# Rescheduling of the conv block's input stage: early weight halves, depthwise tap quotas, wide copies and start of the MLP modulation

A Trainium2 kernel in Tile, reviewed for correctness before it was run.

## The reference

~~~python
import jax
import jax.numpy as jnp
from jax import lax
import numpy as np
D_MODEL = 2048
BATCH = 1
SEQ = 256
DEPTH = 1
N_MIXERS = 3
N_HEADS = 16
HEAD_DIM = D_MODEL // N_HEADS
D_FF = 4 * D_MODEL
CONV_WIDTH = 31
MOBA_BLOCK = 256
MOBA_TOPK = 3
MOBA_Q_CHUNK = 16
FOX_Q_BLOCK = 128
NORM_EPS = 1e-6
NEG_INF = -1e30
LAYER_MIXERS = tuple(i % N_MIXERS for i in range(DEPTH))
N_CONV = LAYER_MIXERS.count(0)
N_MOBA = LAYER_MIXERS.count(1)
N_FOX = LAYER_MIXERS.count(2)
kernel_name = 'hybrid_conv_moba_fox_decoder'
def _rms_norm(x, g):
    xf = x.astype(jnp.float32)
    y = xf * lax.rsqrt(jnp.mean(xf * xf, axis=-1, keepdims=True) + NORM_EPS)
    return (y * g.astype(jnp.float32)).astype(x.dtype)
def _layer_norm(x, g, b):
    xf = x.astype(jnp.float32)
    mu = jnp.mean(xf, axis=-1, keepdims=True)
    var = jnp.mean(jnp.square(xf - mu), axis=-1, keepdims=True)
    y = (xf - mu) * lax.rsqrt(var + NORM_EPS)
    return (y * g.astype(jnp.float32) + b.astype(jnp.float32)).astype(x.dtype)
def _split_heads(z):
    b, s, _ = z.shape
    return z.reshape(b, s, N_HEADS, HEAD_DIM).transpose(0, 2, 1, 3)
def _merge_blocks(o):
    nb, b, h, q, d = o.shape
    return o.transpose(1, 0, 3, 2, 4).reshape(b, nb * q, h * d)
def _conv_mixer(h, w_in, b_in, dw_w, dw_b, ln_g, ln_b, w_out, b_out):
    u = h @ w_in + b_in
    a, gt = jnp.split(u, 2, axis=-1)
    u = a * jax.nn.sigmoid(gt)
    u = lax.conv_general_dilated(
        u, dw_w[:, None, :].astype(u.dtype), window_strides=(1,),
        padding=[(CONV_WIDTH - 1, 0)],
        dimension_numbers=('NWC', 'WIO', 'NWC'),
        feature_group_count=D_MODEL) + dw_b
    u = jax.nn.silu(_layer_norm(u, ln_g, ln_b))
    return u @ w_out + b_out
def _moba_mixer(h, w_qkv, q_g, k_g, w_o):
    b, s, _ = h.shape
    q, k, v = jnp.split(h @ w_qkv, 3, axis=-1)
    q = _rms_norm(_split_heads(q), q_g)
    k = _rms_norm(_split_heads(k), k_g)
    v = _split_heads(v)
    nb = -(-s // MOBA_BLOCK)
    pad = nb * MOBA_BLOCK - s
    kp = jnp.pad(k, ((0, 0), (0, 0), (0, pad), (0, 0)))
    vp = jnp.pad(v, ((0, 0), (0, 0), (0, pad), (0, 0)))
    kb = kp.reshape(b, N_HEADS, nb, MOBA_BLOCK, HEAD_DIM)
    vb = vp.reshape(b, N_HEADS, nb, MOBA_BLOCK, HEAD_DIM)
    kmean = jnp.mean(kb, axis=3)
    topk = min(MOBA_TOPK, nb)
    scale = HEAD_DIM ** -0.5
    n_chunks = s // MOBA_Q_CHUNK
    qc = q.reshape(b, N_HEADS, n_chunks, MOBA_Q_CHUNK, HEAD_DIM).transpose(2, 0, 1, 3, 4)
    blk_ids = jnp.arange(nb)
    gather = jax.vmap(jax.vmap(lambda kk, ii: kk[ii]))
    def chunk(args):
        ci, qi = args
        t0 = ci * MOBA_Q_CHUNK
        cur = t0 // MOBA_BLOCK
        gate = jnp.einsum('bhqd,bhnd->bhqn', qi, kmean).astype(jnp.float32)
        gate = jnp.where(blk_ids < cur, gate, NEG_INF)
        _, sel = lax.top_k(gate, topk)
        valid = sel < cur
        k_sel = gather(kb, sel)
        v_sel = gather(vb, sel)
        s_sel = jnp.einsum('bhqd,bhqkjd->bhqkj', qi, k_sel).astype(jnp.float32) * scale
        s_sel = jnp.where(valid[..., None], s_sel, NEG_INF)
        s_sel = s_sel.reshape(b, N_HEADS, MOBA_Q_CHUNK, topk * MOBA_BLOCK)
        k_own = lax.dynamic_slice_in_dim(kp, cur * MOBA_BLOCK, MOBA_BLOCK, axis=2)
        v_own = lax.dynamic_slice_in_dim(vp, cur * MOBA_BLOCK, MOBA_BLOCK, axis=2)
        s_own = jnp.einsum('bhqd,bhjd->bhqj', qi, k_own).astype(jnp.float32) * scale
        t_pos = t0 + jnp.arange(MOBA_Q_CHUNK)
        s_pos = cur * MOBA_BLOCK + jnp.arange(MOBA_BLOCK)
        s_own = jnp.where(s_pos[None, :] <= t_pos[:, None], s_own, NEG_INF)
        p = jax.nn.softmax(jnp.concatenate([s_sel, s_own], axis=-1), axis=-1)
        p_sel = p[..., :topk * MOBA_BLOCK].reshape(b, N_HEADS, MOBA_Q_CHUNK, topk, MOBA_BLOCK)
        p_own = p[..., topk * MOBA_BLOCK:]
        o = jnp.einsum('bhqkj,bhqkjd->bhqd', p_sel.astype(v.dtype), v_sel)
        o = o + jnp.einsum('bhqj,bhjd->bhqd', p_own.astype(v.dtype), v_own)
        return o
    o = lax.map(chunk, (jnp.arange(n_chunks), qc))
    return _merge_blocks(o) @ w_o
def _fox_mixer(h, w_in, b_f, q_g, k_g, w_o):
    b, s, _ = h.shape
    proj = h @ w_in
    d = D_MODEL
    q = _rms_norm(_split_heads(proj[..., :d]), q_g)
    k = _rms_norm(_split_heads(proj[..., d:2 * d]), k_g)
    v = _split_heads(proj[..., 2 * d:3 * d])
    g_out = proj[..., 3 * d:4 * d]
    log_f = jax.nn.log_sigmoid((proj[..., 4 * d:] + b_f).astype(jnp.float32))
    cum = jnp.cumsum(log_f, axis=1).transpose(0, 2, 1)
    scale = HEAD_DIM ** -0.5
    nqb = s // FOX_Q_BLOCK
    qb = q.reshape(b, N_HEADS, nqb, FOX_Q_BLOCK, HEAD_DIM).transpose(2, 0, 1, 3, 4)
    cq = cum.reshape(b, N_HEADS, nqb, FOX_Q_BLOCK).transpose(2, 0, 1, 3)
    s_pos = jnp.arange(s)
    def block(args):
        bi, qi, ci = args
        t_pos = bi * FOX_Q_BLOCK + jnp.arange(FOX_Q_BLOCK)
        logits = jnp.einsum('bhqd,bhsd->bhqs', qi, k).astype(jnp.float32) * scale
        logits = logits + (ci[..., :, None] - cum[:, :, None, :])
        logits = jnp.where(s_pos[None, :] <= t_pos[:, None], logits, NEG_INF)
        p = jax.nn.softmax(logits, axis=-1)
        return jnp.einsum('bhqs,bhsd->bhqd', p.astype(v.dtype), v)
    o = _merge_blocks(lax.map(block, (jnp.arange(nqb), qb, cq)))
    o = o * jax.nn.sigmoid(g_out)
    return o @ w_o
def _normal(k, shape, scale):
    return scale * jax.random.normal(k, shape, jnp.float32)
def setup_inputs(seed: int = 0) -> dict:
    key = jax.random.key(seed)
    ks = iter(jax.random.split(key, 32))
    d = D_MODEL
    sd = d ** -0.5
    return {
        'x': _normal(next(ks), (BATCH, SEQ, d), 1.0),
        'c': _normal(next(ks), (BATCH, d), 1.0),
        'norm1_g': 1.0 + _normal(next(ks), (DEPTH, d), 0.02),
        'norm2_g': 1.0 + _normal(next(ks), (DEPTH, d), 0.02),
        'mod_w': _normal(next(ks), (DEPTH, d, 6 * d), 0.5 * sd),
        'mod_b': _normal(next(ks), (DEPTH, 6 * d), 0.02),
        'mlp_w1': _normal(next(ks), (DEPTH, d, D_FF), sd),
        'mlp_w2': _normal(next(ks), (DEPTH, D_FF, d), D_FF ** -0.5),
        'conv_w_in': _normal(next(ks), (N_CONV, d, 2 * d), sd),
        'conv_b_in': _normal(next(ks), (N_CONV, 2 * d), 0.02),
        'conv_dw_w': _normal(next(ks), (N_CONV, CONV_WIDTH, d), CONV_WIDTH ** -0.5),
        'conv_dw_b': _normal(next(ks), (N_CONV, d), 0.02),
        'conv_ln_g': 1.0 + _normal(next(ks), (N_CONV, d), 0.02),
        'conv_ln_b': _normal(next(ks), (N_CONV, d), 0.02),
        'conv_w_out': _normal(next(ks), (N_CONV, d, d), sd),
        'conv_b_out': _normal(next(ks), (N_CONV, d), 0.02),
        'moba_w_qkv': _normal(next(ks), (N_MOBA, d, 3 * d), sd),
        'moba_q_g': 1.0 + _normal(next(ks), (N_MOBA, HEAD_DIM), 0.02),
        'moba_k_g': 1.0 + _normal(next(ks), (N_MOBA, HEAD_DIM), 0.02),
        'moba_w_o': _normal(next(ks), (N_MOBA, d, d), sd),
        'fox_w_in': _normal(next(ks), (N_FOX, d, 4 * d + N_HEADS), sd),
        'fox_b_f': 2.0 + _normal(next(ks), (N_FOX, N_HEADS), 0.5),
        'fox_q_g': 1.0 + _normal(next(ks), (N_FOX, HEAD_DIM), 0.02),
        'fox_k_g': 1.0 + _normal(next(ks), (N_FOX, HEAD_DIM), 0.02),
        'fox_w_o': _normal(next(ks), (N_FOX, d, d), sd),
    }
def reference(x, c, norm1_g, norm2_g, mod_w, mod_b, mlp_w1, mlp_w2,
              conv_w_in, conv_b_in, conv_dw_w, conv_dw_b, conv_ln_g, conv_ln_b,
              conv_w_out, conv_b_out, moba_w_qkv, moba_q_g, moba_k_g, moba_w_o,
              fox_w_in, fox_b_f, fox_q_g, fox_k_g, fox_w_o):
    cond = jax.nn.silu(c)
    for i in range(DEPTH):
        kind = LAYER_MIXERS[i]
        j = i // N_MIXERS
        mod = cond @ mod_w[i] + mod_b[i]
        sh1, sc1, g1, sh2, sc2, g2 = jnp.split(mod, 6, axis=-1)
        h = _rms_norm(x, norm1_g[i]) * (1.0 + sc1[:, None, :]) + sh1[:, None, :]
        if kind == 0:
            y = _conv_mixer(h, conv_w_in[j], conv_b_in[j], conv_dw_w[j], conv_dw_b[j],
                            conv_ln_g[j], conv_ln_b[j], conv_w_out[j], conv_b_out[j])
        elif kind == 1:
            y = _moba_mixer(h, moba_w_qkv[j], moba_q_g[j], moba_k_g[j], moba_w_o[j])
        else:
            y = _fox_mixer(h, fox_w_in[j], fox_b_f[j], fox_q_g[j], fox_k_g[j], fox_w_o[j])
        x = x + (1.0 + g1[:, None, :]) * y
        h = _rms_norm(x, norm2_g[i]) * (1.0 + sc2[:, None, :]) + sh2[:, None, :]
        u = jnp.square(jax.nn.relu(h @ mlp_w1[i]))
        x = x + (1.0 + g2[:, None, :]) * (u @ mlp_w2[i])
    return x
_drawn_inputs = setup_inputs
def setup_inputs(seed=0):
    import zlib
    import numpy as np
    out = dict(_drawn_inputs(seed))
    spreads = {}
    factors = {'norm1_g': 4.607,
     'norm2_g': 3.335,
     'conv_b_in': 4.783,
     'conv_ln_g': 4.246,
     'conv_ln_b': 4.767,
     'conv_b_out': 2.942,
     'conv_dw_b': 7.004}
    for name, (base, spread) in spreads.items():
        noise = np.random.default_rng([zlib.crc32(name.encode()), seed]).standard_normal(out[name].shape)
        drawn = base * np.exp(spread * noise) if base else spread * noise
        out[name] = jnp.asarray(drawn.astype(out[name].dtype))
    for name, factor in factors.items():
        out[name] = (out[name] * factor).astype(out[name].dtype)
    return out
~~~

## The kernel before

This version passed the check below.

Parts that the change does not touch are left out, as marked.

~~~python
from contextlib import ExitStack
from functools import partial
from itertools import chain
import concourse.bass as bass
import concourse.tile as tile
from concourse import mybir
from concourse._compat import with_exitstack
F32 = mybir.dt.float32
F32R = mybir.dt.float32r
AF = mybir.ActivationFunctionType
ALU = mybir.AluOpType
PSUM = bass.MemoryType.PSUM
P = 128
T = 256
D = 2048
KT = D // P
FF = 4 * D
QUARTERS = FF // D
TAPS = 31
PAD = TAPS - 1
EPS = 1e-6
VEC = {}
# ... lines 23 to 29 left out
NVEC = _at
SH1, SC1, G1, SH2, SC2, G2 = range(6)
GROUPS = [[4 * w + b for b in range(4)] for w in (G1, SC2)]
ROWS = [nb for g in GROUPS for nb in g if nb != GROUPS[1][-1]]
TILES = [SC2 * KT + KT - 4 + j for j in range(2)]
COLS = [w * KT + k for k in range(KT) for w in (SC1, SH1)]
COLS += [w * KT + k for w in (SH2, G2) for k in range(KT)]
COLS += [SC2 * KT + KT - 2 + j for j in range(2)]
RAW = 7
FIRST = 3
PE_TILES = (0, 1, 9, 10, 12, 14, 15)
CONV_AT = {9: (0,), 10: (1,), 11: (9,), 12: (10,), 14: (12,), 15: (14,)}
POOL_TILE = 7
POOL_TAPS = {8: 2, 9: 7, 10: 7, 11: 7, 12: 7}
ADVANCE = {6: 30, 7: 14, 8: 14, 9: 44, 10: 44, 11: 40, 12: 31, 13: 15, 14: 99}
PAIRS = ((2, 3), (4, 5), (6, 8))
SINGLE = (11, 13)
SHIFT = 2
SHIFT_AT = 9
COPY_AT = {8: 0, 9: 1, 10: 9, 11: 10, 13: 12}
PADDING = 560
UNSHIFTED = 9
LATE_IN = [0] * 8 + [3, 4, 4, 5, 3, 1, 0, 10]
AHEAD = 2
LATE_OUT = [1, 1, 2, 3, 3, 4, 1, 0]
COLS_IN = 1
URGENT = 400
WHOLE = 7
BANKS = WHOLE + 1
SPLIT_KS = KT // 2
HALVED = (7, 8, 9)
AHEAD_OF = {8: 7, 9: 9}
LOWS_AT = {8: (8, 0), 9: (8, 1), 10: (9, 0), 11: (9, 1)}
EARLY_U = 5
UNSCALED = 1
K_OUTER = [("out", 0), ("up", 0, 1)]
PLAIN_KS = 8
K_ORDER = (4, 5, 6, 7, 0, 1, 2, 3)
SPLIT_LOADS = [("col", SC1 * KT + KT - 1), ("col", SH1 * KT + KT - 1), ("first", KT - 1)]
POOLED = [("out", i) for i in range(6)] + [("up", 0, 1), ("up", 0, 2)]
IN_PSUM = range(1, 6)
LATE_GATE = {("up", 0): [0, 0, 1, 1, 1, 1, 1, 1], ("down", 0): [1, 0, 0, 1, 0, 1, 1, 0], ("up", 1): [0, 0, 1, 0, 0, 0, 0, 0],
             ("down", 1): [0, 1, 0, 1, 0, 0, 0, 0], ("up", 2): [0, 0, 1, 0, 0, 0, 0, 0], ("down", 2): [0, 1, 0, 0, 0, 1, 0, 0]}
SEVEN = (1, 2, 3)
SUMS_AT = (2, 1, 3, 4)
SEVEN_JOBS = (1, 5, 7, (2,), 3, (3,), 6, (6,), 2, 4, (7,))
PLAIN = {"x": 4, "w": 0, "z": 1, "y": 5}
PLUS = {5: "w", 7: "z", 6: "z", 4: "y"}
LAST_JOBS = (4, (1,), 6, (5,), (7,), (3,), 5, (6,), (2,), 1, (4,), 3, 7)
EIGHT = (1, 2, 3)
TILE_OF = {"x": (2, 0), "w": (0, 0), "z": (0, 1), "y": (2, 1)}
MORE = {(0, 0): (1, ALU.add), (0, 1): (5, ALU.add), (1, 1): (7, ALU.subtract)}
ADDED = 3
COPY_OUT = [job for q in SEVEN for job in (("seven", q, 1), ("seven", q, 5), ("seven", q, 7), ("up", q, 2))]
OPERAND = {1: "x", 5: "x", 6: "x", 4: "x", 7: "w", 3: "z", 2: "y"}
@with_exitstack
def conv_block(ctx: ExitStack, tc: tile.TileContext, x, vec, dwq, c_row, mod_r, mod_t, mod_c, w_first, w_half, w_in, w_out, w1, w2, out):
    nc = tc.nc
    const = ctx.enter_context(tc.tile_pool(name="const", bufs=1))
    wts = ctx.enter_context(tc.tile_pool(name="wts", bufs=1))
    acts = ctx.enter_context(tc.tile_pool(name="acts", bufs=1))
    scratch = ctx.enter_context(tc.tile_pool(name="scratch", bufs=1, space=bass.MemoryType.DRAM))
    tmp = ctx.enter_context(tc.tile_pool(name="tmp", bufs=2))
    ps = ctx.enter_context(tc.tile_pool(name="ps", bufs=2, space=PSUM))
    v = const.tile([P, NVEC], F32, name="v")
    cond = const.tile([P, KT, P], F32, name="cond")
# ... lines 96 to 98 left out
    dwq_sb = const.tile([P, 32 * len(PE_TILES)], F32, name="dwq_sb")
# ... lines 100 to 102 left out
    early_scope = tc.tile_pool(name="early", bufs=1)
    early = early_scope.__enter__()
    ubufs = [early.tile([P, PAD + T + 1], F32, name=f"u{i}") for i in range(EARLY_U)]
    start_scope = tc.tile_pool(name="start", bufs=1)
    start_pool = start_scope.__enter__()
    xs = start_pool.tile([P, KT, T], F32, name="x0")
    for i in range(2):
        nc.sync.dma_start(xs[:, 8 * i : 8 * i + 8, :], x[:, 8 * i : 8 * i + 8, :])
    eps = const.tile([P, 1], F32, name="eps")
    nc.gpsimd.memset(eps, EPS)
    ones = const.tile([P, P], F32, name="ones")
    nc.gpsimd.memset(ones, 1.0)
    cz = const.tile([P, KT, 35], F32, name="cz")
# ... lines 116 to 121 left out
    for i in range(2):
        p = ps.tile([P, 2, 2 * T], F32, name="mm", bufs=2)
# ... lines 124 to 130 left out
    modc = const.tile([P, 6 * KT], F32, name="modc")
    for w in (SC1, G1, SC2, G2):
        nc.vector.tensor_scalar(col("modb", w * KT, KT), col("modb", w * KT, KT), 1.0, None, op0=ALU.add)
    amps = {w: const.tile([P, KT], F32, name=f"amp{w}") for w in (SC1, SC2)}
    warm = const.tile([P, 2], F32, name="warm")
# ... lines 136 to 141 left out
    HALF = KT // 2
# ... lines 143 to 176 left out
    def top_up():
        while todo and waiting[home(todo[0])] < room[home(todo[0])]:
# ... lines 179 to 181 left out
            if tag == "raw":
                raw[key] = wts.tile([P, KT, P], F32, name="raw", bufs=RAW)
            elif tag == "first":
                raw[key] = start_pool.tile([P, 2 * BANKS, P], F32, name="first", bufs=FIRST)
            elif tag == "x":
                raw[key] = x_pool.tile([P, KT, T], F32, name="x1")
# ... lines 188 to 191 left out
            with tc.issue_after(state["load"].ins) if "load" in state else ExitStack():
# ... lines 193 to 199 left out
                else:
                    state["load"] = nc.sync.dma_start(raw[key], source(key))
    def take(key, hold=False):
        assert order[state["used"]] == key, (order[state["used"]], key)
        state["used"] += 1
# ... lines 205 to 210 left out
    def split_w(key, engine, w=None, hs=range(2), at=0):
# ... lines 212 to 215 left out
        for h in hs:
            ks = slice(h * HALF - at, (h + 1) * HALF - at)
            hi = wts.tile([P, HALF, P], F32R, name="hi", bufs=6)
            lo = wts.tile([P, HALF, P], F32R, name="lo", bufs=6)
# ... lines 220 to 231 left out
            halves[h] = hi, lo
    def split_act(dst, src, on_act=True):
        if on_act:
            state["hi_end"] = nc.scalar.activation(dst[:, :, 0:T], src, AF.Copy).ins
# ... lines 236 to 269 left out
    def regions(job):
        if job[0] == "up" or job[1] not in EIGHT or job[1] < QUARTERS - 1 and job[2] >= 4:
            p = ps.tile([P, 2, 2 * T], F32, name="mm", bufs=2)
# ... lines 273 to 275 left out
        if job[2] == 4:
            state["both"] = [ps.tile([P, 2, 2 * T], F32, name="mm", bufs=2) for _ in range(2)]
# ... lines 278 to 366 left out
    def homes(q, k2):
        if q == QUARTERS - 1:
            both = [acts.tile([P, 2, 2 * T], F32R, name="hl", bufs=HALF) for _ in range(2)]
            return [(s[:, :, 0:T], s[:, :, T : 2 * T]) for s in both]
        if k2 == 0:
            s = pairs_in(wts.tile([P, KT, P], F32R, name="raw", bufs=RAW).rearrange("p k n -> p (k n)"), 4)
        else:
            s = pairs_in(const.tile([P, NVEC], F32R, name="v"), 2)
            s += pairs_in(const.tile([P, KT, 35], F32R, name="cz").rearrange("p k n -> p (k n)"), 1)
            s += pairs_in(x_pool.tile([P, KT, 32], F32R, name="shz").rearrange("p k n -> p (k n)"), 1)
# ... lines 377 to 379 left out
    def keep_squares(q, n, h):
        if n == 1 and h == 0:
            squared[1] = pairs_in(const.tile([P, NVEC], F32, name="v"), 2)
        if n == 0 and h == 0:
            tables = const.tile([P, KT, 35], F32, name="cz"), x_pool.tile([P, KT, 32], F32, name="shz")
            squared[0] = [pairs_in(s.rearrange("p k n -> p (k n)"), 1)[0] for s in tables]
        return squared[n][h]
    def make_half_sums(q, k2):
        a, b = c, d = [squared[n][k2] for n in range(2)]
        if q < QUARTERS - 1 and k2 == 1:
            c = as_pair(tmp.tile([P, 512], F32, name="rowsb", bufs=1))
            d = as_pair(mp.tile([P, 512], F32, name="q5", bufs=1))
# ... lines 392 to 459 left out
    def load_sum(m):
        sums_of[m] = []
        for h in range(2):
            s = mp.tile([P, 2, 2 * T], F32R, name="u2", bufs=HALF)
# ... lines 464 to 478 left out
    def new_flat():
        return scratch.tile([4, 8, 32, P], F32, name="flat", bufs=3)
# ... lines 481 to 494 left out
    def square(q, n, halves):
        for h, s in enumerate(halves):
# ... lines 497 to 504 left out
            u2[k2] = mp.tile([P, 2, 2 * T], F32R, name="u2", bufs=HALF)
# ... lines 506 to 520 left out
    def mod_chunk(nb, kg, w=None):
# ... lines 522 to 525 left out
        if begin:
            mod_finish()
            row_ps.append(ps.tile([P, 512], F32, name="row", bufs=1))
# ... lines 529 to 533 left out
        if end:
            r = tmp.tile([P, 512], F32, name="rowsb", bufs=1)
# ... lines 536 to 546 left out
    def shift_row(at, w):
        if at == 0:
            row_ps.append(ps.tile([P, 512], F32, name="row", bufs=1))
# ... lines 550 to 555 left out
    def fold_shift():
        n = 2 * UNSCALED
        r = tmp.tile([P, 512], F32, name="rowsb", bufs=1)
        p = ps.tile([P, 512], F32, name="row", bufs=1)
# ... lines 560 to 574 left out
    def mod_finish():
        while pending:
            ats, nj, r = pending.pop(0)
            n = len(ats)
            p = ps.tile([P, 512], F32, name="row", bufs=1)
# ... lines 580 to 633 left out
    def mcol(which, k):
        return modc[:, which * KT + k : which * KT + k + 1]
    def column_sum(p, tiles, first=True, last=True):
        for i, s in enumerate(tiles):
            end = nc.tensor.matmul(p, ones, s, start=first and i == 0, stop=last and i == len(tiles) - 1).ins
# ... lines 639 to 652 left out
    def ps_two():
        return ps.tile([P, 2, T], F32, name="acc", bufs=2)
    def two():
        return tmp.tile([P, 2, T], F32, name="two", bufs=6)
# ... lines 657 to 663 left out
    def new_hl(k2):
        hl[k2] = acts.tile([P, 2, 2 * T], F32R, name="hl", bufs=HALF)
        return hl[k2]
    def modulate(k2, r, sh, sc):
        n, h = ps_two(), new_hl(k2)
        for c in range(2):
# ... lines 670 to 673 left out
        for c in range(2):
            state["root"] = nc.scalar.activation(h[:, c, 0:T], n[:, c, :], AF.Identity, bias=mcol(sh, 2 * k2 + c)).ins
        for c in range(2):
            state["lo_end"] = nc.vector.scalar_tensor_tensor(
                h[:, c, T : 2 * T], n[:, c, :], mcol(sh, 2 * k2 + c), h[:, c, 0:T].bitcast(F32),
                op0=ALU.add, op1=ALU.subtract,
            ).ins
    def squares(src, s=None):
        s = early.tile([P, 4, T], F32, name="sq") if s is None else s
        nc.scalar.activation(s, src, AF.Square)
        return s
    rows = [("mod", nb, kg) for nb in ROWS for kg in range(4)]
    late = rows[:-4] + [("tile", at) for at in TILES] + rows[-4:] + [("col", SH2 * KT + k) for k in range(COLS_IN, KT)]
    cols_in = [("col", SH2 * KT + k) for k in range(COLS_IN)]
    scales = [("col", SC2 * KT + KT - 2 + j) for j in range(2)]
    last = [("col", G2 * KT + k) for k in range(KT)]
    jobs = [("in", i) for i in range(KT)] + [("out", i) for i in range(HALF)]
# ... lines 691 to 704 left out
    for job in jobs:
        n = quota.get(job, 0)
        after[job], late = late[:n], late[n:]
        if job == ("in", KT - 3):
# ... lines 709 to 715 left out
    def by_col(k):
        return [("col", SC1 * KT + k), ("col", SH1 * KT + k)]
    def held_w(*ks):
        return [("first", k) for k in ks]
    for k in range(KT):
        order += by_col(k) + held_w(k)
        order += [("half", i, 0) for i in AHEAD_OF if AHEAD_OF[i] == k]
    order += [("half", WHOLE, 1), ("vec", 0)]
    parts_early = [("out", 1, 0)]
    for n, job in enumerate(jobs):
        if n >= WHOLE and n < len(jobs) - 1:
            if jobs[n + 1] in [("in", i) for i in HALVED]:
                order += [("half", n + 1, 1)]
            elif jobs[n + 1][0] == "seven":
                order += [jobs[n + 1][:2] + (m, c) for m in {1: "xw", 7: "z", 2: "y"}.get(jobs[n + 1][2], "") for c in range(2)]
            elif jobs[n + 1][0] == "eight":
                order += [half_tile(jobs[n + 1][1], m) for m in {1: "xw", 7: "z", 2: "y"}.get(jobs[n + 1][2], "")]
            else:
                order += [jobs[n + 1] + (c,) for c in range(2) if jobs[n + 1] + (c,) not in order]
        if job == ("out", 0):
            order += [("x", 0)]
        order += after[job][: AHEAD + 1] + parts_early + after[job][AHEAD + 1 :] if n == KT - 1 else after[job]
    def splits(job):
        if job[0] == "eight":
# ... lines 740 to 746 left out
        if job in (("up", 0, 0), ("up", 0, 1)):
            ws = [take(job + (c,)) for c in range(2)]
            hs = (0, 1) if job[2] < UNSCALED else (1, 0)
            def split_half(h, c):
# ... lines 751 to 757 left out
            if job[2] < UNSCALED:
                for half in halves[1:]:
                    split_half(*half)
            else:
                state["rest"] = [partial(split_half, *half) for half in halves[1:]]
            return
        if job[0] == "in" and job[1] in HALVED:
            w = take(("half", job[1], 1))
            for c in range(2):
                with urgent():
# ... lines 768 to 780 left out
    def evac(p, cs=slice(0, 2), out=None):
        t1 = two()[:, cs, :]
        t2 = two()[:, cs, :] if out is None else out
        nc.scalar.activation(t1, p[:, cs, T : 2 * T], AF.Copy)
        nc.vector.tensor_tensor(t2, p[:, cs, 0:T], t1, op=ALU.add)
        return t2
    todo += order
    top_up()
    p = ps.tile([P, 512], F32, name="small", bufs=1)
# ... lines 790 to 799 left out
    with urgent():
        part = two()[:, 0, :]
        nc.scalar.activation(part, p[:, 0:T], AF.Copy)
        p = ps.tile([P, 512], F32, name="row", bufs=1)
        nc.tensor.matmul(p[:, 0:T], ones, part, start=True, stop=True)
        r1 = tmp.tile([P, T], F32, name="r", bufs=1)
        rms_factor(p[:, 0:T], p[:, T : 2 * T], r1, 32)
    def pair(p):
        return p.rearrange("p (c t) -> p c t", c=2)
    held = []
    for _ in range(2):
        p = ps.tile([P, 2, 2 * T], F32, name="mm", bufs=2)
        held += [pair(p[:, n, :]) for n in range(2)]
    held += [ps.tile([P, 2, T], F32, name="acc", bufs=2) for _ in range(2)]
    held += [pair(ps.tile([P, 512], F32, name=name, bufs=1)) for name in ("small", "row")]
    def in_order(op):
        with tc.issue_after(state["dve"].ins) if "dve" in state else ExitStack():
            state["dve"] = op()
    def first_mm(k, h):
        w = take(("first", k))
        with tc.issue_after(state["step_end"].ins) if k else ExitStack():
            for n in range(BANKS if k < SPLIT_KS else WHOLE):
                for c in range(2):
                    step = nc.tensor.matmul(
                        held[n][:, c, :], w[:, 2 * n + c, :], h, start=k == 0 and c == 0,
                        stop=k == (KT if n < WHOLE else SPLIT_KS) - 1, skip_group_check=True,
                    )
        state["step_end"] = step
    def last_half(w, h, engine_end):
        some = min(HALF, 2 * WHOLE - h * HALF)
        hi, lo = [wts.tile([P, HALF, P], F32R, name=name, bufs=6)[:, 0:some] for name in ("hi", "lo")]
        with tc.issue_after(engine_end):
            end = nc.scalar.activation(hi, w[:, h * HALF : h * HALF + some, :], AF.Copy).ins
        return hi, lo, end
    def last_low(w, h, hi, lo):
        some = min(HALF, 2 * WHOLE - h * HALF)
        in_order(lambda: nc.vector.tensor_tensor(lo, w[:, h * HALF : h * HALF + some, :], hi.bitcast(F32), op=ALU.subtract))
    def keep_part(i, bank):
        with tc.issue_after(state["hi_end"]):
            state["hi_end"] = nc.scalar.activation(kept_part[i], bank, AF.Copy).ins
    def early_split(i, c):
        hi, lo = [wts.tile([P, HALF, P], F32R, name=name, bufs=6) for name in ("hi", "lo")]
        w = early_w[i][:, c * HALF : (c + 1) * HALF]
        with tc.issue_after(state["hi_end"]):
            state["hi_end"] = nc.scalar.activation(hi, w, AF.Copy).ins
        in_order(lambda: nc.vector.tensor_tensor(lo, w, hi.bitcast(F32), op=ALU.subtract))
        parts["in", i, c] = [(hi, lo), None]
        if c == 1:
            release()
    def early_mm(i, c):
        if c == 0:
            state["early"] = pair(ps.tile([P, 512], F32, name="row", bufs=1))
        with tc.issue_after(state["step_end"].ins):
            mm(state["early"], c, ("in", i, c), hl, range(SPLIT_KS), True, (0, SPLIT_KS - 1))
        state["step_end"] = state["mm_end"]
        if c == 1:
            keep_part(i, state["early"])
    def last_mm(m, halves):
        for h, (hi, lo) in enumerate(halves):
            for a, b in ((hi, slice(0, T)), (lo, slice(0, T)), (hi, slice(T, 2 * T))):
                with tc.issue_after(state["step_end"].ins):
                    for n in range(a.shape[1] // 2):
                        for c in range(2):
                            step = nc.tensor.matmul(
                                held[HALF // 2 * h + n][:, c, :], a[:, 2 * n + c, :], m[:, b], start=False,
                                stop=b.start == T, skip_group_check=True,
                            )
                state["step_end"] = step
    scaled_out = {}
    early_w = {}
    kept_part = {WHOLE: pair(tmp.tile([P, 512], F32, name="rowsb", bufs=1))}
    both = early.tile([P, 4, T], F32, name="sq")
# ... lines 872 to 877 left out
    def act_low(k):
        c = k % 2
        dst, src = hl[k // 2][:, c, :], scaled_out[k]
        in_order(lambda: nc.vector.tensor_tensor(dst[:, T : 2 * T], src, dst[:, 0:T].bitcast(F32), op=ALU.subtract))
    for k in range(KT):
        c = k % 2
        for i in (i for i in AHEAD_OF if AHEAD_OF[i] == k - 1):
            early_w[i] = take(("half", i, 0), True)
        if k:
            take_col(SC1 * KT + k)
            act_low(k - 1)
        if c == 0:
            n = two()
            in_order(lambda: nc.vector.tensor_tensor(n, pair_of(xs, k // 2), spread(r1), op=ALU.mult))
            h2 = two()
            new_hl(k // 2)
        if k:
            take_col(SH1 * KT + k)
        h = h2[:, c, :]
        last = k == KT - 1
        if k == SPLIT_KS:
            keep_part(WHOLE, held.pop())
        if last:
            w = take(("first", k))
            hi_a, lo_a, state["hi_end"] = last_half(w, 0, state["hi_end"])
            last_low(w, 0, hi_a, lo_a)
        with tc.issue_after(state["hi_end"]) if last else ExitStack():
            nc.scalar.activation(h, n[:, c, :], AF.Identity, scale=amps[SC1][:, k : k + 1], bias=mcol(SH1, k))
        if k == 10:
            table(AF.Sigmoid, h[:, 0:1])
        state["hi_end"] = nc.scalar.activation(hl[k // 2][:, c, 0:T], h, AF.Copy).ins
        scaled_out[k] = h
        if k in LOWS_AT:
            early_split(*LOWS_AT[k])
        if not last:
            first_mm(k, h)
        if k in LOWS_AT:
            early_mm(*LOWS_AT[k])
    act_low(KT - 1)
    hi_b, lo_b, state["hi_end"] = last_half(w, 1, state["hi_end"])
    last_low(w, 1, hi_b, lo_b)
    last_mm(hl[HALF - 1][:, 1, :], ((hi_a, lo_a), (hi_b, lo_b)))
    start_scope.__exit__(None, None, None)
    conv_pool = tc.tile_pool(name="conv", bufs=1)
    cp = conv_pool.__enter__()
    cv_pool = tc.tile_pool(name="cvs", bufs=1, side="right")
    cvp = cv_pool.__enter__()
    cvs = [cvp.tile([P, 4, T], F32, name=f"cv{i}") for i in range(4)]
    def cv(k):
        return cvs[k // 4][:, k % 4, :]
    u = {}
    ubufs += [cp.tile([P, PAD + T + 1], F32, name=f"u{i}") for i in range(EARLY_U, 9)]
# ... lines 930 to 946 left out
    def one_sum(ct):
        acc = ps_two()[:, 0, :]
        for j in range(TAPS):
            tap(cv(ct) if j == TAPS - 1 else acc, None if j == 0 else acc, ct, j)
            yield
    def two_sums(ct):
        accs = [ps_two()[:, 0, :] for _ in range(2)]
        rest = cp.tile([P, T], F32, name="rest", bufs=1)
        for j in range(TAPS):
            acc = accs[j % 2]
            tap(rest if j == TAPS - 1 else acc, None if j < 2 else acc, ct, j)
            yield
        join(cv(ct), accs[1], rest)
    taken_taps = iter(range(1, TAPS))
    def shared_taps(n):
        at, total = POOL_TILE, cv(POOL_TILE)
        slots = [cvs[3][:, m, :] for m in range(4)] + [cv(11)]
        slots += [cp.tile([P, T], F32, name="part", bufs=2) for _ in range(n - len(slots))]
# ... lines 965 to 984 left out
    def find_shift():
        state["small"] = ps.tile([P, 512], F32, name="small", bufs=1)
        p = state["small"][:, 0:T]
        end = column_sum(p, [cv(k) for k in range(SHIFT)])
        state["shift"] = cp.tile([P, T], F32, name="shift", bufs=1)
        for dst in (state["small"][:, T : 2 * T], state["shift"]):
            nc.scalar.activation(dst, p, AF.Copy, scale=-1.0 / (SHIFT * P))
        return end
    def add_shift(tiles, n):
        by = state["small"][:, None, T : 2 * T].to_broadcast([P, n, T])
        return nc.vector.tensor_tensor(tiles, tiles, by, op=ALU.add).ins
# ... lines 996 to 1006 left out
    def fold_stats(sums):
        st = ps.tile([P, 2, 2 * T], F32, name="mm", bufs=2)
# ... lines 1009 to 1017 left out
    def copy_wide(ct, both=True):
        wides[ct] = cp.tile([P, 4, T + 28], F32, name="wide", bufs=2)
# ... lines 1020 to 1028 left out
    def make_diag(ct):
        diags[ct] = cp.tile([P, 32, 32], F32, name="diag", bufs=2)
# ... lines 1031 to 1038 left out
    def pe_conv(ct, sq=None):
        wide = wides.pop(ct)
        diag = diags.pop(ct)
        p = ps.tile([P, 2, 2 * T], F32, name="mm", bufs=2)[:, 0, 0:T] if sq is None else ps_two()[:, 0, :]
# ... lines 1043 to 1048 left out
        with urgent():
# ... lines 1050 to 1055 left out
            if sq is not None:
                nc.scalar.activation(sq, cv(ct), AF.Square)
    def gate(i, t2):
        sg = two()[:, 0, :]
        state["sg"] = nc.scalar.activation(sg, t2[:, 1, :], AF.Sigmoid, bias=col("b_in", KT + i))
# ... lines 1061 to 1116 left out
    for n, job in enumerate(jobs):
# ... lines 1118 to 1137 left out
        if kind == "seven":
            if i == 1:
                bank = {m: ps.tile([P, 512], F32, name=name, bufs=1) for m, name in ((1, "small"), (5, "row"))}
                bank.update({m: ps_two().rearrange("p a t -> p (a t)") for m in (6, 7)})
                bank.update({2: bank[1], 3: bank[5], 4: bank[7]})
                kept_of.update({1: tmp.tile([P, 512], F32, name="rowsb", bufs=1),
                                5: mp.tile([P, 512], F32, name="q5", bufs=1), 7: pad[:, 0:512]})
# ... lines 1145 to 1151 left out
        if kind == "eight":
            if i == 1:
                kept_of.update({1: tmp.tile([P, 512], F32, name="rowsb", bufs=1),
                                5: mp.tile([P, 512], F32, name="q5", bufs=1), 7: pad[:, 0:512]})
                bank = {m: ps.tile([P, 512], F32, name=name, bufs=1) for m, name in ((1, "small"), (5, "row"))}
# ... lines 1157 to 1172 left out
        elif job == ("in", WHOLE):
            p = pair(ps.tile([P, 512], F32, name="row", bufs=1))
        elif not by_tokens(job):
            p = ps.tile([P, 2, 2 * T], F32, name="mm", bufs=2)
# ... lines 1177 to 1213 left out
        elif by_tokens(job):
            if n < len(jobs) - 1:
                mm_tokens(sums[kind, i // 2], job, u2 if kind == "down" else hl)
            else:
                whole, (t, _, p) = sums.pop((kind, i // 2))
                own = ps.tile([P, 512], F32, name="small", bufs=1)[:, 0:T]
                for piece in (whole, (t, slice(0, T), p[:, 0:T]), (t, slice(T, 2 * T), own)):
# ... lines 1221 to 1223 left out
        else:
            for c in range(2):
                if job == ("out", HALF - 1):
                    mm(apart[c], 0, job + (c,), hl, merged=True)
                else:
                    mm(p, c, job + (c,), hl, merged=kind == "out")
        with tc.issue_after(state["mm_end"].ins) if kind == "in" else ExitStack():
            mod_finish()
        if n == KT - 3:
            for key in cols_in:
                w = take(key)
                with tc.issue_after(state["tap"]):
                    state["col"] = mod_col(key[1], w).ins
        if n == KT - 2:
            scale_col(scales[0])
            taken = take(scales[1])
        if n == KT - 1:
            scale_col(scales[1], taken)
        if kind == "in":
            with urgent(), tc.issue_after(state["col"]) if n >= KT - 3 else ExitStack():
                if i in HALVED:
                    nc.vector.tensor_tensor(p[:, :, 0:T], p[:, :, 0:T], kept_part[i], op=ALU.add)
# ... lines 1246 to 1250 left out
            if n == KT - 4:
                nc.gpsimd.tensor_tensor(cv(POOL_TILE), cv(POOL_TILE), state["shift"], op=ALU.add)
            if n == KT - 4:
                add_shift(cvs[0], 4)
                add_shift(cvs[1][:, 0:3, :], 3)
            if n == KT - 2:
                add_shift(cvs[2][:, 0:3, :], 3)
            if n == KT - 1:
                state["e_end"] = nc.vector.tensor_tensor(cv(12), cv(12), state["shift"], op=ALU.add).ins
            if n == KT - 1:
                rows = list(after[job])
                with tc.issue_after(state["mm_end"].ins):
                    stats(2)
                with tc.issue_after(state["stats_end"].ins):
                    mods(rows[:AHEAD])
                del rows[:AHEAD]
            for ct in CONV_AT.get(n, ()):
                with tc.issue_after(state["row_end" if n == KT - 1 else "mm_end"].ins):
                    mix(ct)
                if n == KT - 1:
                    state["e_end"] = state["cv_end"]
                    break
                with tc.issue_after(state["conv_end"].ins):
# ... lines 1274 to 1280 left out
            with tc.issue_after(state["gated"]):
                advance(ADVANCE.get(n, 0))
            if n < KT - 1:
                continue
# ... lines 1285 to 1287 left out
            sq = early.tile([P, 4, T], F32, name="sq")
            for k in range(12, 15):
                nc.scalar.activation(sq[:, k - 12, :], cv(k), AF.Square)
            table(AF.Abs_reciprocal_sqrt, sq[:, 2, 0:1])
            sums = two()[:, 0, :]
            with urgent(), tc.issue_after(state["conv_end"].ins):
                sum_round([(cv(k), sq[:, k - 12, :]) for k in (12, 13)], last=(1,))
                sum_round([(cv(14), sq[:, 2, :])], last=(0,))
                nc.scalar.activation(sums, state["small"][:, 0:T], AF.Copy)
            with tc.issue_after(state["stats_end"].ins):
                mods(rows[:1])
# ... lines 1299 to 1301 left out
            with urgent(), tc.issue_after(state["row_end"].ins):
                st = fold_stats(sums)
                add_stats(st, [(cv(15), sq15[:, 1, :])], True)
            conv_pool.__exit__(None, None, None)
            early_scope.__exit__(None, None, None)
            x_pool = ctx.enter_context(tc.tile_pool(name="res", bufs=1))
            room["x"] = 1
            shz = x_pool.tile([P, KT, 32], F32, name="shz")
            nc.gpsimd.memset(shz, 0.0)
            shc = x_pool.tile([P, 2 * UNSCALED], F32, name="shc")
            gb = x_pool.tile([P, KT], F32, name="gb")
            rest2 = x_pool.tile([P, KT], F32, name="rest2")
# ... lines 1314 to 1321 left out
            with urgent():
                mu = cvp.tile([P, T], F32, name="mu")
                mu2 = cvp.tile([P, T], F32, name="mu2")
                factor = ps.tile([P, 512], F32, name="small", bufs=1)
# ... lines 1326 to 1361 left out
            sqacc = acts.tile([P, T], F32, name="sqacc")
            pad_pool = ctx.enter_context(tc.tile_pool(name="pad", bufs=1, side="right"))
            pad = pad_pool.tile([P, PADDING], F32, name="pad")
            mp = ctx.enter_context(tc.tile_pool(name="mlp", bufs=1, side="right"))
# ... lines 1366 to 1370 left out
        if kind == "out":
# ... lines 1372 to 1382 left out
            else:
                t2 = p[:, :, 0:T]
                with urgent():
                    for c in range(2):
                        k = 2 * i + c
                        with tc.issue_after(state["next_hi"]) if i == HALF - 2 else ExitStack():
                            nc.scalar.activation(t2[:, c, :], t2[:, c, :], AF.Identity, scale=mcol(G1, k), bias=gb[:, k : k + 1])
                    nc.vector.tensor_tensor(xp, t2, xp, op=ALU.add)
                nc.scalar.activation(ss, xp, AF.Square)
            if i == 0:
# ... lines 1393 to 1396 left out
            if 2 * i < PLAIN_KS:
                a = two()
                for c in range(2):
                    k = 2 * i + c
                    nc.scalar.activation(a[:, c, :], xp[:, c, :], AF.Copy, scale=amps[SC2][:, k : k + 1])
                xa[i] = mp.tile([P, 2, 2 * T], F32R, name="u2", bufs=HALF)
                split_act(xa[i], a)
            if i == IN_PSUM[0]:
                state["cond"] = []
                for h in range(2):
                    half = ps.tile([P, 2, 2 * T], F32, name="mm", bufs=2).rearrange("p a b -> p (a b)")
                    with tc.issue_after(state["silu"]):
                        nc.scalar.activation(half, cb[:, h * HALF * P : (h + 1) * HALF * P], AF.Copy)
                    state["cond"].append(half)
            if i == IN_PSUM[-1] + 1:
                del state["cond"]
# ... lines 1413 to 1415 left out
            if i == HALF - 1:
                mod_finish()
                cs = slice(SH2 * KT, SH2 * KT + KT)
                nc.vector.tensor_tensor(rest2, rest2, col("modb", SH2 * KT, KT), op=ALU.add)
                nc.vector.tensor_tensor(modc[:, cs], modc[:, cs], rest2, op=ALU.add)
                nc.scalar.activation(shz[:, :, 0], modc[:, SH2 * KT : SH2 * KT + KT], AF.Copy)
                sp = ps.tile([P, 512], F32, name="small", bufs=1)
                r2 = sp[:, 0:T]
        elif kind == "up":
            if job[1:] == (0, 0):
                t2 = state["scaled"] = two()
                with urgent():
                    nc.scalar.activation(t2, p[:, :, 0:T], AF.Copy)
                for n2, k2 in enumerate(K_ORDER):
                    with urgent():
                        modulate(k2, r2, SH2, SC2)
                        if n2 == 3:
                            nc.vector.tensor_tensor(t2, t2, spread(r2), op=ALU.mult)
                    if n2 == 1:
                        with tc.issue_after(state["root"]):
                            for split_half in state.pop("rest"):
                                split_half()
                    if n2 == 2:
                        with tc.issue_after(state["mm_end"].ins):
                            fold_shift()
                    if 2 * k2 >= PLAIN_KS:
                        for c in range(2):
                            mm(p, c, job + (c,), hl, range(2 * k2, 2 * k2 + 2), True, (PLAIN_KS, KT - 1), T)
                state["modulated"] = state["lo_end"]
                state["gate_bias"] = x_pool.tile([P, KT], F32, name="gb")
                with tc.issue_after(state["root"]):
                    nc.scalar.activation(state["gate_bias"], col("modb", G2 * KT, KT), AF.Copy)
            if plain:
                with urgent():
                    t2, a = state.pop("scaled"), two()
                    nc.vector.tensor_tensor(t2, p[:, :, T : 2 * T], t2, op=ALU.add)
                    for c in range(2):
                        at = 2 * i + c
                        nc.scalar.activation(t2[:, c, :], t2[:, c, :], AF.Relu, bias=shc[:, at : at + 1])
                    nc.vector.tensor_tensor(a, t2, t2, op=ALU.mult)
                u2[i] = mp.tile([P, 2, 2 * T], F32R, name="u2", bufs=HALF)
                split_act(u2[i], a)
            elif not by_tokens(job):
                with urgent():
                    t2 = evac(p)
                    a = two()
                    nc.vector.scalar_tensor_tensor(a, t2, 0.0, t2, op0=ALU.max, op1=ALU.mult)
                u2[i] = mp.tile([P, 2, 2 * T], F32R, name="u2", bufs=HALF)
                split_act(u2[i], a)
            elif i % 2 and job[1] in SEVEN:
                if i == 3 and job[1] in EIGHT[:-1]:
                    room["raw"] -= 1
                at_job(n + 1, block_out, n + 1, job[1], i // 2, sums.pop((kind, i // 2)))
                for k2 in range(2) if i == 7 and job[1] in EIGHT else ():
                    at_job(n + 1, make_half_sums, job[1], k2)
            elif i % 2:
                with urgent():
                    turn_block(job[1], i // 2, sums.pop((kind, i // 2)))
            with tc.issue_after(state["modulated"]):
                mods(after[job])
            if job[1] == 0:
                if i == 0:
                    turned = scratch.tile([KT, P, T], F32, name="turned")
                    y = xs.rearrange("p k t -> p (k t)").rearrange("p (b f) -> p b f", b=2)
                turn(i)
        else:
            with tc.issue_after(state["w_lo"]), tc.issue_after(state.get("drain", state["w_lo"])):
                mods(after[job])
            if job[1] == 0 and i in SUMS_AT:
                if i == SUMS_AT[0]:
                    kept = scratch.tile([4, P, HALF, 2, P], F32, name="kept")
                with tc.issue_after(state["w_lo"]):
                    make_sums(SUMS_AT.index(i))
            if job == ("down", 2, 1):
                gates = scratch.tile([1, D], F32, name="gates")
# ... lines 1491 to 1520 left out
def kernel(x, c, norm1_g, norm2_g, mod_w, mod_b, mlp_w1, mlp_w2, conv_w_in, conv_b_in, conv_dw_w,
# ... lines 1522 to 1535 left out
    pick = np.tile(np.eye(32, 4, dtype=np.float32), (4, 1))
# ... lines 1537 to 1553 left out
    arrays = {
        "x": np.ascontiguousarray(np.asarray(x)[0].T.reshape(KT, P, T).transpose(1, 0, 2)),
        "vec": np.ascontiguousarray(np.concatenate(
            [cols(c), cols(norm1_g), cols(norm2_g), cols(mod_b), pick, cols(conv_b_in), cols(conv_dw_b),
             cols(conv_ln_g), cols(conv_ln_b), cols(conv_b_out), dww, np.eye(P, dtype=np.float32), fold, np.tile(np.eye(32, dtype=np.float32), (4, 1))], axis=1)),
# ... lines 1559 to 1571 left out
    aps = [nc.dram_tensor(n, a.shape, F32, kind="ExternalInput").ap() for n, a in arrays.items()]
    out = nc.dram_tensor("out", (T, D), F32, kind="ExternalOutput").ap()
# ... lines 1574 to 1578 left out
~~~

## The change

The change tightens the schedule around the first projection and the depthwise convolution. The early half-weights of inputs 8 and 9 are split and multiplied as one batch ahead of the step's main matmuls, with the `row` bank written first so that it can be evacuated sooner. Wide copies for the first two TensorE convolutions move one job earlier, and some VectorE taps move from jobs 6–8 to jobs 12–13 with the total unchanged. The last shift is taken from its PSUM copy, and the first MLP modulation is issued ahead of the scaled copy.

~~~diff
--- before.py
+++ after.py
@@ -40,14 +40,14 @@
 PE_TILES = (0, 1, 9, 10, 12, 14, 15)
 CONV_AT = {9: (0,), 10: (1,), 11: (9,), 12: (10,), 14: (12,), 15: (14,)}
 POOL_TILE = 7
 POOL_TAPS = {8: 2, 9: 7, 10: 7, 11: 7, 12: 7}
-ADVANCE = {6: 30, 7: 14, 8: 14, 9: 44, 10: 44, 11: 40, 12: 31, 13: 15, 14: 99}
+ADVANCE = {6: 26, 7: 12, 8: 12, 9: 44, 10: 44, 11: 40, 12: 35, 13: 19, 14: 99}
 PAIRS = ((2, 3), (4, 5), (6, 8))
 SINGLE = (11, 13)
 SHIFT = 2
 SHIFT_AT = 9
-COPY_AT = {8: 0, 9: 1, 10: 9, 11: 10, 13: 12}
+COPY_AT = {7: 0, 8: 1, 10: 9, 11: 10, 13: 12}
 PADDING = 560
 UNSHIFTED = 9
 LATE_IN = [0] * 8 + [3, 4, 4, 5, 3, 1, 0, 10]
 AHEAD = 2
@@ -57,10 +57,9 @@
 WHOLE = 7
 BANKS = WHOLE + 1
 SPLIT_KS = KT // 2
 HALVED = (7, 8, 9)
-AHEAD_OF = {8: 7, 9: 9}
-LOWS_AT = {8: (8, 0), 9: (8, 1), 10: (9, 0), 11: (9, 1)}
+EARLY_AT = {8: 8, 10: 9}
 EARLY_U = 5
 UNSCALED = 1
 K_OUTER = [("out", 0), ("up", 0, 1)]
 PLAIN_KS = 8
@@ -718,9 +717,9 @@
     def held_w(*ks):
         return [("first", k) for k in ks]
     for k in range(KT):
         order += by_col(k) + held_w(k)
-        order += [("half", i, 0) for i in AHEAD_OF if AHEAD_OF[i] == k]
+        order += [("half", EARLY_AT[k + 1], 0)] if k + 1 in EARLY_AT else []
     order += [("half", WHOLE, 1), ("vec", 0)]
     parts_early = [("out", 1, 0)]
     for n, job in enumerate(jobs):
         if n >= WHOLE and n < len(jobs) - 1:
@@ -817,9 +816,9 @@
             state["dve"] = op()
     def first_mm(k, h):
         w = take(("first", k))
         with tc.issue_after(state["step_end"].ins) if k else ExitStack():
-            for n in range(BANKS if k < SPLIT_KS else WHOLE):
+            for n in ([WHOLE] if k < SPLIT_KS else []) + list(range(WHOLE)):
                 for c in range(2):
                     step = nc.tensor.matmul(
                         held[n][:, c, :], w[:, 2 * n + c, :], h, start=k == 0 and c == 0,
                         stop=k == (KT if n < WHOLE else SPLIT_KS) - 1, skip_group_check=True,
@@ -880,24 +879,28 @@
         dst, src = hl[k // 2][:, c, :], scaled_out[k]
         in_order(lambda: nc.vector.tensor_tensor(dst[:, T : 2 * T], src, dst[:, 0:T].bitcast(F32), op=ALU.subtract))
     for k in range(KT):
         c = k % 2
-        for i in (i for i in AHEAD_OF if AHEAD_OF[i] == k - 1):
-            early_w[i] = take(("half", i, 0), True)
+        ahead = EARLY_AT.get(k)
+        if ahead:
+            early_w[ahead] = take(("half", ahead, 0), True)
+            early_split(ahead, 0)
         if k:
             take_col(SC1 * KT + k)
             act_low(k - 1)
         if c == 0:
             n = two()
             in_order(lambda: nc.vector.tensor_tensor(n, pair_of(xs, k // 2), spread(r1), op=ALU.mult))
             h2 = two()
             new_hl(k // 2)
+        if k == SPLIT_KS:
+            keep_part(WHOLE, held.pop())
+        if ahead:
+            early_split(ahead, 1)
         if k:
             take_col(SH1 * KT + k)
         h = h2[:, c, :]
         last = k == KT - 1
-        if k == SPLIT_KS:
-            keep_part(WHOLE, held.pop())
         if last:
             w = take(("first", k))
             hi_a, lo_a, state["hi_end"] = last_half(w, 0, state["hi_end"])
             last_low(w, 0, hi_a, lo_a)
@@ -906,14 +909,12 @@
         if k == 10:
             table(AF.Sigmoid, h[:, 0:1])
         state["hi_end"] = nc.scalar.activation(hl[k // 2][:, c, 0:T], h, AF.Copy).ins
         scaled_out[k] = h
-        if k in LOWS_AT:
-            early_split(*LOWS_AT[k])
+        for c in range(2) if ahead else ():
+            early_mm(ahead, c)
         if not last:
             first_mm(k, h)
-        if k in LOWS_AT:
-            early_mm(*LOWS_AT[k])
     act_low(KT - 1)
     hi_b, lo_b, state["hi_end"] = last_half(w, 1, state["hi_end"])
     last_low(w, 1, hi_b, lo_b)
     last_mm(hl[HALF - 1][:, 1, :], ((hi_a, lo_a), (hi_b, lo_b)))
@@ -1255,9 +1256,9 @@
                 add_shift(cvs[1][:, 0:3, :], 3)
             if n == KT - 2:
                 add_shift(cvs[2][:, 0:3, :], 3)
             if n == KT - 1:
-                state["e_end"] = nc.vector.tensor_tensor(cv(12), cv(12), state["shift"], op=ALU.add).ins
+                state["e_end"] = add_shift(cvs[3][:, 0:1, :], 1)
             if n == KT - 1:
                 rows = list(after[job])
                 with tc.issue_after(state["mm_end"].ins):
                     stats(2)
@@ -1423,13 +1424,15 @@
                 r2 = sp[:, 0:T]
         elif kind == "up":
             if job[1:] == (0, 0):
                 t2 = state["scaled"] = two()
-                with urgent():
-                    nc.scalar.activation(t2, p[:, :, 0:T], AF.Copy)
                 for n2, k2 in enumerate(K_ORDER):
+                    with urgent(), tc.issue_after(state["lo_end"]) if n2 == 1 else ExitStack():
+                        modulate(k2, r2, SH2, SC2)
                     with urgent():
-                        modulate(k2, r2, SH2, SC2)
+                        if n2 == 0:
+                            with tc.issue_after(state["root"]):
+                                nc.scalar.activation(t2, p[:, :, 0:T], AF.Copy)
                         if n2 == 3:
                             nc.vector.tensor_tensor(t2, t2, spread(r2), op=ALU.mult)
                     if n2 == 1:
                         with tc.issue_after(state["root"]):
~~~

## The check

The check is the build for the chip, then a run in the instruction-level simulator with its race detector on. The run must end, and the outputs must be finite and agree with the reference within bounds. The ways it can end:

A. it passes
B. a data race: two accesses to the same memory (SBUF, PSUM or DRAM) that nothing orders, a PSUM bank conflict among them
C. a semaphore race: a wait that different increments can meet, or an increment or clear that is not ordered with a wait and can change what the wait sees
D. deadlock or hang: instructions wait on each other for ever, whether the build finds the cycle, the simulator stops, or the run times out
E. NaN or inf turns up in an output or on the way
F. wrong values: finite, but they differ from the reference by more than the check allows
G. a read of memory that was never written or still holds another tile's data, or an access out of bounds
H. the build refuses the kernel: no space, an operand or instruction that the hardware rules do not allow, or a check of the builder such as low-precision accumulation
I. the chip stops the program with an error

## The review, before the run

**Early halves.** The load order is unchanged: `EARLY_AT` puts half 8 after k=7 and half 9 after k=9, as `AHEAD_OF` did, and the takes still come first in k=8 and k=10. The `order` assertion holds. `hi`/`lo` get four early tiles plus two from `last_half`, which is six for `bufs=6`. `early_mm(8, c)` reads `hl` for k 0..7. The last low half comes from `act_low(7)`, emitted earlier in the same trip. Safe.

**`row` bank.** The held tile is complete at k=7 and read by `keep_part(WHOLE, held.pop())`. Only then does `early_mm` write a new `row`, and `keep_part(8)` precedes the tile for 9. Putting `WHOLE` first changes no start or stop flag: each bank still starts once, at k=0, c=0. Safe.

**Rebinding `c`** in `for c in range(2) if ahead else ()` is harmless. Later uses are local to helpers, and the next trip reassigns it.

**Wide copies.** Slots hold {0}, {0,1}, then 9 replaces 0 after its convolution in job 9, and 10 replaces 1. Two buffers suffice, and an earlier copy only helps reuse of `ubufs`.

**cv(12) shift.** `state["small"][:, T : 2 * T]` holds the same value as `state["shift"]`. No visible allocation rebinds `small` before `factor`. There is one PSUM input, which the Trainium skill's PSUM page allows for VectorE. The [P,1,T] shapes agree.

**Modulation.** The copy to `t2` still precedes the first `mm(..., T)` into `p`. `root` and `lo_end` exist when used. Safe.

**Tap quotas: the place that deserves the least trust.** `one_sum` yields 31 times per tile, so a pair costs 62. `PAIRS` costs 186 and `SINGLE` costs 62.

The old quotas through job 11 were 30+14+14+44+44+40 = 186, exactly the three pairs. Job 12 then ran 31 taps, exactly tile 11. The new quotas through job 11 are 26+12+12+44+44+40 = 178, eight short. They leave pair (6, 8) at 54 of 62, or 27 taps per tile if its two sums alternate. The body that joins a pair is not shown. Alternation is the evident reason for pairing, since `two_sums` alternates accumulators for a single tile.

Job 12 (`n == KT - 4`) runs `add_shift(cvs[1][:, 0:3, :], 3)` **before** `advance(ADVANCE.get(n, 0))`. That slice is cv(4), cv(5) and cv(6). `one_sum` writes the tile only on its last tap: `tap(cv(ct) if j == TAPS - 1 else acc, ...)`. So cv(6) has not been written when `add_shift` reads it.

Dependencies follow program order, so the framework cannot repair this. It sees a read with no writer, then a later write ordered behind it. The missing eight taps run in job 12's quota of 35, after the read.

`cvs` is a fresh right-side pool opened after the start pool closes. Its bytes are either NaN or an earlier tile's, and the simulator objects to either. Had it let the read through, the final tap would overwrite cv(6) without the shift, giving wrong layer-norm statistics.

cv(8) is safe because its shift waits for job 14. Tile 11 finishing in job 13 looks harmless.

The escape is that a pair runs its tiles one after the other. cv(6) would then finish at tap 155, below 178.

Chances: A 17%, B 1%, C 1%, D 3%, E 6%, F 7%, G 60%, H 4%, I 1%.

Forecast: G.

## The result

The version read memory that it had not written, or went out of bounds.

~~~text
RuntimeError: Attempt to read data for sbuf tensor cv1_847 (id: 130) accessed memory that's potentially conflicting with
  - first_571 (line 184, id: 99)
~~~

## The repair

A later version passed the same check. Against the failing version:

~~~diff
--- before.py
+++ after.py
@@ -35,19 +35,19 @@
 COLS = [w * KT + k for k in range(KT) for w in (SC1, SH1)]
 COLS += [w * KT + k for w in (SH2, G2) for k in range(KT)]
 COLS += [SC2 * KT + KT - 2 + j for j in range(2)]
 RAW = 7
 FIRST = 3
 PE_TILES = (0, 1, 9, 10, 12, 14, 15)
 CONV_AT = {9: (0,), 10: (1,), 11: (9,), 12: (10,), 14: (12,), 15: (14,)}
 POOL_TILE = 7
 POOL_TAPS = {8: 2, 9: 7, 10: 7, 11: 7, 12: 7}
-ADVANCE = {6: 26, 7: 12, 8: 12, 9: 44, 10: 44, 11: 40, 12: 35, 13: 19, 14: 99}
+ADVANCE = {6: 26, 7: 12, 8: 12, 9: 44, 10: 46, 11: 46, 12: 31, 13: 15, 14: 99}
 PAIRS = ((2, 3), (4, 5), (6, 8))
 SINGLE = (11, 13)
 SHIFT = 2
 SHIFT_AT = 9
 COPY_AT = {7: 0, 8: 1, 10: 9, 11: 10, 13: 12}
 PADDING = 560
 UNSHIFTED = 9
 LATE_IN = [0] * 8 + [3, 4, 4, 5, 3, 1, 0, 10]
 AHEAD = 2
~~~

## Why

The fault lies in the tap budget:

`ADVANCE = {6: 26, 7: 12, 8: 12, 9: 44, 10: 44, 11: 40, 12: 35, 13: 19, 14: 99}`

Every key is a job number, and the value is read here as the most taps that `advance` issues for that job (99 for job 14 is more than remain); the body of `advance` is left out. One tile takes 31 taps, because `one_sum` yields once for each of `TAPS`. The three pairs `PAIRS = ((2, 3), (4, 5), (6, 8))` therefore cost 186.

| Version | Running totals through jobs 6 to 11 |
|---|---|
| before | 30, 44, 58, 102, 146, 186 |
| failing | 26, 38, 50, 94, 138, 178 |
| repaired | 26, 38, 50, 94, 140, 186 |

The change kept the sum through job 13 at 232, but it moved eight taps behind a reader.

That reader stands in job 12, where `n == KT - 4`: `add_shift(cvs[1][:, 0:3, :], 3)`. It reads and rewrites cv(4), cv(5) and cv(6). In the same trip, `advance` comes later in the code. So the shift sees only what jobs 6 to 11 produced.

At 178 taps, pairs (2, 3) and (4, 5) are complete, having used 124. Pair (6, 8) has 54 of its 62. In `one_sum` a tile reaches SBUF only on its last tap, `tap(cv(ct) if j == TAPS - 1 else acc, ...)`. With the two sums alternating, each stands at 27 taps and cv(6) has never been written.

`cvs` comes from a pool opened after `start_scope.__exit__(None, None, None)`. The message shows that part of cv1's bytes still belonged to a `first` tile, allocated from `start_pool`. `cv1` is `cvs[1]`, which holds cv(4) to cv(7). The simulator refused the read on exactly those grounds.

No wait could have helped. The read of cv(6) has no earlier writer in the code shown, and the tap that writes cv(6) comes after it.

The repair changes one line. Raising job 10 from 44 to 46 and job 11 from 40 to 46 brings the total back to 186 before job 12. All three pairs are then written before the shift of job 12, which reads cv(4) to cv(6). This is a cure and not a silencing, since the producer again stands before the consumer.

Lowering job 12 to 31 and job 13 to 15 only returns the eight taps and keeps the total at 232. Those two values do not bear on this read. Whether larger values there would also pass was not run.

The rest of the change stays in the passing version: `EARLY_AT`, `COPY_AT`, `WHOLE` first in `first_mm`, the cv(12) shift taken from PSUM, and the reordered modulation. None of it caused the failure.

Some things are not settled. The message names the tensor and not the reading instruction, and some lines of that job are left out. The body that steps a pair is left out too. Alternation is inferred, and the result supports it: run one after the other, cv(6) would have ended at tap 155, and 178 taps would have sufficed.

## On a chip

By the code, it would do harm on a chip. The shift would be added to stale bytes, and the last tap would later overwrite cv(6) with its unshifted sum, leaving 128 channels without the shift that their neighbours received before the layer norm. The size of the output error is not shown, and this version was not run on a chip.

## The review in hindsight

The review was right in both letter and cause. The deciding step was to sum the quotas up to the reader instead of over the whole table: "The new quotas through job 11 are 26+12+12+44+44+40 = 178, eight short." It then placed `add_shift(cvs[1][:, 0:3, :], 3)` before `advance` within job 12 and noted that a tile is written only on its last tap.

It also named an assumption it could not check, that a pair alternates its two sums, and worked out what the other reading would give (155). The result bears the assumption out.

The places it closed as safe (load order, the `row` bank, wide copies, the cv(12) shift, the modulation) all stayed in the passing version. One remark stays untested in part: "Tile 11 finishing in job 13 looks harmless." The repair put job 12 back to 31, so no passing run shown has taps of tile 11 in job 13.

## What to carry to other kernels

When a change moves work between slots of a schedule table, an unchanged total does not show that each consumer still comes after the work it needs. Compute the running sum up to each consumer and compare it with what that consumer needs, counting whether the slot's own quota comes before or after the consumer in the code. If a producer writes its destination only on its last step, being a few steps short leaves the whole tile unwritten. Automatic dependency tracking follows program order and cannot supply a writer that the code places later.
